# First phase of the trunk kernel: pinned Scalar and Vector order, weight and x loads issued ahead, sums of squares shared between two engines

A Trainium2 kernel in Tile, reviewed for correctness before it was run.

## The reference

~~~python
import jax, jax.numpy as jnp
from jax import lax
import numpy as np
D_MODEL = 1024
BATCH = 1
SEQ = 2048
DEPTH = 1
CHUNK = 64
Q_BLOCK = 2 * CHUNK
CONV_WIDTH = 31
D_CONV = D_MODEL // 2
SB_HEADS = 8
SB_HEAD_DIM = 64
D_SB = SB_HEADS * SB_HEAD_DIM
EPS = 1e-6
IN_SIZES = (2 * D_CONV, D_CONV, D_SB, D_SB, D_SB, D_SB, D_MODEL, D_MODEL)
D_IN = sum(IN_SIZES)
IN_SPLITS = tuple(int(i) for i in np.cumsum(IN_SIZES)[:-1])
kernel_name = "hybrid_conformer_conv_stickbreaking_gated"
def rms_norm(x, g):
    xf = x.astype(jnp.float32)
    y = xf * lax.rsqrt(jnp.mean(xf * xf, axis=-1, keepdims=True) + EPS)
    return (y * g.astype(jnp.float32)).astype(x.dtype)
def layer_norm(x, g, b):
    xf = x.astype(jnp.float32)
    mu = jnp.mean(xf, axis=-1, keepdims=True)
    xc = xf - mu
    var = jnp.mean(xc * xc, axis=-1, keepdims=True)
    y = xc * lax.rsqrt(var + EPS) * g.astype(jnp.float32) + b.astype(jnp.float32)
    return y.astype(x.dtype)
def conformer_conv_branch(glu_in, gate, w_dw, b_dw, ln_g, ln_b, w_proj):
    a, b = jnp.split(glu_in, 2, axis=-1)
    u = a * jax.nn.sigmoid(b)
    u = lax.conv_general_dilated(
        u, w_dw[:, None, :].astype(u.dtype), window_strides=(1,),
        padding=[(CONV_WIDTH - 1, 0)],
        dimension_numbers=("NWC", "WIO", "NWC"),
        feature_group_count=D_CONV) + b_dw
    u = layer_norm(u, ln_g, ln_b)
    u = jax.nn.silu(u) * jax.nn.silu(gate)
    return u @ w_proj
def stick_breaking_attention(q, k, v):
    scale = SB_HEAD_DIM ** -0.5
    seq = q.shape[1]
    outs = []
    for start in range(0, seq, Q_BLOCK):
        end = start + Q_BLOCK
        qb = q[:, start:end]
        kb = k[:, :end]
        vb = v[:, :end]
        z = jnp.einsum("bqhd,bkhd->bhqk", qb, kb,
                       preferred_element_type=jnp.float32) * scale
        t_idx = start + jnp.arange(Q_BLOCK)[:, None]
        s_idx = jnp.arange(end)[None, :]
        mask = s_idx < t_idx
        log_beta = jax.nn.log_sigmoid(z)
        log_1m_beta = jnp.where(mask, log_beta - z, 0.0)
        suffix = lax.cumsum(log_1m_beta, axis=3, reverse=True) - log_1m_beta
        weights = jnp.where(mask, jnp.exp(log_beta + suffix), 0.0)
        outs.append(jnp.einsum("bhqk,bkhd->bqhd", weights.astype(v.dtype), vb))
    return jnp.concatenate(outs, axis=1)
def head_rms_norm(x, g):
    xf = x.astype(jnp.float32)
    y = xf * lax.rsqrt(jnp.mean(xf * xf, axis=-1, keepdims=True) + EPS)
    return (y * g.astype(jnp.float32)).astype(x.dtype)
def setup_inputs(seed: int = 0) -> dict:
    key = jax.random.key(seed)
    ks = jax.random.split(key, 16)
    f32 = jnp.float32
    x = jax.random.normal(ks[0], (BATCH, SEQ, D_MODEL), f32)
    c = jax.random.normal(ks[1], (BATCH, D_MODEL), f32)
    w_ada = jax.random.normal(ks[2], (DEPTH, D_MODEL, 3 * D_MODEL), f32) * (0.1 * D_MODEL ** -0.5)
    b_small = 0.02 * jax.random.normal(ks[3], (DEPTH, 3 * D_MODEL), f32)
    b_ada = b_small + jnp.concatenate(
        [jnp.zeros((DEPTH, 2 * D_MODEL), f32), jnp.ones((DEPTH, D_MODEL), f32)], axis=-1)
    norm_g = 1.0 + 0.02 * jax.random.normal(ks[4], (DEPTH, D_MODEL), f32)
    w_in = jax.random.normal(ks[5], (DEPTH, D_MODEL, D_IN), f32) * D_MODEL ** -0.5
    q_gain = 1.0 + 0.02 * jax.random.normal(ks[6], (DEPTH, SB_HEAD_DIM), f32)
    k_gain = 1.0 + 0.02 * jax.random.normal(ks[7], (DEPTH, SB_HEAD_DIM), f32)
    w_dw = jax.random.normal(ks[8], (DEPTH, CONV_WIDTH, D_CONV), f32) * CONV_WIDTH ** -0.5
    b_dw = 0.02 * jax.random.normal(ks[9], (DEPTH, D_CONV), f32)
    ln_g = 1.0 + 0.02 * jax.random.normal(ks[10], (DEPTH, D_CONV), f32)
    ln_b = 0.02 * jax.random.normal(ks[11], (DEPTH, D_CONV), f32)
    w_conv_out = jax.random.normal(ks[12], (DEPTH, D_CONV, D_MODEL), f32) * D_CONV ** -0.5
    w_sb_out = jax.random.normal(ks[13], (DEPTH, D_SB, D_MODEL), f32) * D_SB ** -0.5
    w_out = jax.random.normal(ks[14], (DEPTH, D_MODEL, D_MODEL), f32) * D_MODEL ** -0.5
    return {"x": x, "c": c, "w_ada": w_ada, "b_ada": b_ada, "norm_g": norm_g, "w_in": w_in,
            "q_gain": q_gain, "k_gain": k_gain, "w_dw": w_dw, "b_dw": b_dw, "ln_g": ln_g,
            "ln_b": ln_b, "w_conv_out": w_conv_out, "w_sb_out": w_sb_out, "w_out": w_out}
def reference(x, c, w_ada, b_ada, norm_g, w_in, q_gain, k_gain, w_dw, b_dw, ln_g, ln_b,
              w_conv_out, w_sb_out, w_out):
    bsz, seq, _ = x.shape
    c_act = jax.nn.silu(c)
    for l in range(DEPTH):
        mod = c_act @ w_ada[l] + b_ada[l]
        shift, scale, gate = jnp.split(mod[:, None, :], 3, axis=-1)
        h = rms_norm(x, norm_g[l]) * (1.0 + scale) + shift
        u = h @ w_in[l]
        glu_in, gate_a, q, k, v, gate_b, m_a, m_b = jnp.split(u, IN_SPLITS, axis=-1)
        y_a = conformer_conv_branch(glu_in, gate_a, w_dw[l], b_dw[l], ln_g[l], ln_b[l], w_conv_out[l])
        q = head_rms_norm(q.reshape(bsz, seq, SB_HEADS, SB_HEAD_DIM), q_gain[l])
        k = head_rms_norm(k.reshape(bsz, seq, SB_HEADS, SB_HEAD_DIM), k_gain[l])
        v = v.reshape(bsz, seq, SB_HEADS, SB_HEAD_DIM)
        o = stick_breaking_attention(q, k, v).reshape(bsz, seq, D_SB)
        y_b = (o * jax.nn.silu(gate_b)) @ w_sb_out[l]
        y = jax.nn.sigmoid(m_a) * y_a + jax.nn.sigmoid(m_b) * y_b
        x = x + gate * (y @ w_out[l])
    return x
_drawn_inputs = setup_inputs
def setup_inputs(seed=0):
    import zlib
    import numpy as np
    out = dict(_drawn_inputs(seed))
    spreads = {}
    factors = {'norm_g': 6.537, 'q_gain': 8.0, 'k_gain': 8.0, 'b_dw': 7.866, 'ln_g': 8.0, 'ln_b': 8.0}
    for name, (base, spread) in spreads.items():
        noise = np.random.default_rng([zlib.crc32(name.encode()), seed]).standard_normal(out[name].shape)
        drawn = base * np.exp(spread * noise) if base else spread * noise
        out[name] = __import__('jax').numpy.asarray(drawn.astype(out[name].dtype))
    for name, factor in factors.items():
        out[name] = (out[name] * factor).astype(out[name].dtype)
    return out
~~~

## The kernel before

This version passed the check below.

Parts that the change does not touch are left out, as marked.

~~~python
from contextlib import ExitStack
import concourse.bass as bass
import concourse.tile as tile
from concourse import mybir
from concourse.masks import make_identity
from concourse._compat import with_exitstack
F32 = mybir.dt.float32
F32R = mybir.dt.float32r
BF16 = mybir.dt.bfloat16
I32 = mybir.dt.int32
AF = mybir.ActivationFunctionType
ALU = mybir.AluOpType
AX = mybir.AxisListType
PSUM = bass.MemoryType.PSUM
DRAM = bass.MemoryType.DRAM
P = 128
SEQ = 2048
D = 1024
KC = D // P
CH = 512
NCH = SEQ // CH
NTB = SEQ // P
DC = 512
JC = DC // P
CW = 31
NH = 8
HD = 64
EPS = 1e-6
MAGIC = 0x5F3759DF
NXT = 6
NWA = 4
RATE = 2.9
NEARLY = 3
HT = SEQ // 2
UW = HT + CW // 2 + 1
LATE = 600
B_GLU_A, B_GLU_B, B_GA = 0, 4, 8
B_GB, B_MA, B_MB = 24, 28, 36
def f(ap):
    return ap.bitcast(F32)
@with_exitstack
def trunk_kernel(
    ctx: ExitStack,
    tc: tile.TileContext,
    x_n: bass.AP,
    x_t: bass.AP,
    c: bass.AP,
    w_ada: bass.AP,
    b_ada: bass.AP,
    norm_g: bass.AP,
    w_in: bass.AP,
    w_qkv: bass.AP,
    q_gain: bass.AP,
    k_gain: bass.AP,
    w_dw: bass.AP,
    b_dw: bass.AP,
# ... lines 57 to 61 left out
):
    nc = tc.nc
    cp = ctx.enter_context(tc.tile_pool(name="cp", bufs=1))
    dp = ctx.enter_context(tc.tile_pool(name="dp", bufs=1, space=DRAM))
    def dram(name, shape, dt):
        return dp.tile(shape, dt, name=name, tag=name)
    def rsqrt(pool, v, n, tag, keep=lambda i: i):
        y = pool.tile([P, n], F32, tag=tag + "y", name=tag + "y")
        t = pool.tile([P, n], F32, tag=tag + "t", name=tag + "t")
        keep(nc.vector.tensor_scalar(
            out=y.bitcast(I32), in0=v.bitcast(I32), scalar1=-0.5, scalar2=MAGIC,
            op0=ALU.mult, op1=ALU.add))
        for _ in range(3):
            keep(nc.vector.scalar_tensor_tensor(out=t, in0=y, scalar=-0.5, in1=y,
                                                op0=ALU.mult, op1=ALU.mult))
            keep(nc.vector.tensor_tensor(out=t, in0=t, in1=v, op=ALU.mult))
            keep(nc.vector.scalar_tensor_tensor(out=y, in0=t, scalar=1.5, in1=y,
                                                op0=ALU.add, op1=ALU.mult))
        return y
    def split_into(src, hi, lo, lo_eng=None, queue=None):
        for o in range(0, 1024, CH):
            s = slice(o, o + CH)
            wl = wpa.tile([P, CH], F32, tag="wl", name="wl", bufs=2)
            (queue or nc.sync).dma_start(wl, src[:, s])
            nc.scalar.copy(out=hi[:, s], in_=wl)
            (lo_eng or nc.gpsimd).tensor_tensor(out=lo[:, s], in0=wl, in1=f(hi[:, s]),
                                                op=ALU.subtract)
    def load_piece(pool, src, lo_eng=None, queue=None):
        hi = pool.tile([P, 1024], F32R, tag="whi", name="whi")
        lo = pool.tile([P, 1024], F32R, tag="wlo", name="wlo")
        split_into(src, hi, lo, lo_eng, queue)
        return hi, lo
    pin = [False]
    def mm(*a, **k):
        i = nc.tensor.matmul(*a, **k)
        if pin[0]:
            tc.keep_in_program_order(i)
    def tr(*a):
        i = nc.tensor.transpose(*a)
        if pin[0]:
            tc.keep_in_program_order(i)
    def mm3(ps, whi, wlo, rhi, rlo, start, stop):
        mm(ps, whi, rhi, start=start, stop=False)
        mm(ps, whi, rlo, start=False, stop=False)
        mm(ps, wlo, rhi, start=False, stop=stop)
    def dense(ps, w, rhs, nk, k0=0):
        whi, wlo = w
        rhi, rlo = rhs
        for kc in range(nk):
            s = slice((k0 + kc) * P, (k0 + kc + 1) * P)
            mm3(ps, whi[:, s], wlo[:, s], rhi[kc], rlo[kc], kc == 0, kc == nk - 1)
    ident = cp.tile([P, P], F32, name="ident")
    make_identity(nc, ident)
    invc = cp.tile([P, 1], F32, name="invc")
# ... lines 116 to 126 left out
    wpa = ctx.enter_context(tc.tile_pool(name="wpa", bufs=2))
    hst = ExitStack()
    hp = hst.enter_context(tc.tile_pool(name="hp", bufs=1))
    hT_ = {}
    def h_tiles(pool, g):
        hT_[g] = tuple([pool.tile([P, CH], F32R, name=f"h{p}{kc}_{g}") for kc in range(KC)]
                       for p in ("hi", "lo"))
    def hT(g):
        return hT_[g]
    blocks = []
    for j in range(KC):
        blocks.append((B_MA + j, ma_d[j]))
        blocks.append((B_MB + j, mb_d[j]))
    ORDER = list(reversed(range(NCH)))
    for g in ORDER[:3]:
        h_tiles(hp, g)
    with ExitStack() as s1:
        sm = s1.enter_context(tc.tile_pool(name="sm1", reuse_waits="tile", bufs=2,
                                           side="right"))
        def load_const(ap, n, name):
            t = sm.tile([P, n], F32, name=name, bufs=1)
            nc.sync.dma_start(t, ap)
            return t
        npiece = [0]
        def piece(src):
            npiece[0] += 1
            return load_piece(wpb if npiece[0] % 3 == 0 else wpa, src)
        def nat_mm(ps, w2, b, half, i, kc, start, stop):
            rh, rl = hT(b)
            t = slice((2 * half + i) * P, (2 * half + i + 1) * P)
            w = slice((kc % 4) * 256, (kc % 4 + 1) * 256)
            wh, wl = w2[kc // 4][0][:, w], w2[kc // 4][1][:, w]
            mm(ps[:, i, :], rh[kc][:, t], wh, start=start, stop=False)
            mm(ps[:, i, :], rh[kc][:, t], wl, start=False, stop=False)
            mm(ps[:, i, :], rl[kc][:, t], wh, start=False, stop=stop)
        def nat_tile(pd, w2, b, half):
            ps = pd.tile([P, 2, 256], F32, tag="pd", name="pd")
            for i in range(2):
                for kc in range(KC):
                    nat_mm(ps, w2, b, half, i, kc, kc == 0, kc == KC - 1)
            return ps
        sq_ = ExitStack()
        qp = sq_.enter_context(tc.tile_pool(name="qp", reuse_waits="tile", bufs=1, side="right"))
        pd = sq_.enter_context(tc.tile_pool(name="pd1", reuse_waits="tile", bufs=5, space=PSUM))
        pt = sq_.enter_context(tc.tile_pool(name="pt1", reuse_waits="tile", bufs=3, space=PSUM))
        mod = sm.tile([P, 24], F32, name="mod", bufs=1)
        gate = cp.tile([P, KC], F32, name="gate")
        def mod_col(j, ca, wa):
            nc.sync.dma_start(wa, w_ada[j])
            return nc.vector.scalar_tensor_tensor(out=wa, in0=wa, scalar=1.0, in1=ca,
                                                  op0=ALU.mult, op1=ALU.mult,
                                                  accum_out=mod[:, j:j + 1])
# ... lines 179 to 181 left out
        def keep(i):
            return tc.keep_in_program_order(i) if pin[0] else i
        def later(n, fn):
            deferred.append([n, fn])
        def tick():
            for d in deferred:
# ... lines 188 to 195 left out
        def pump(n):
            with tc.high_priority(offset=-LATE):
                for _ in range(min(n, len(todo))):
                    todo.pop(0)()
        def qk_group(grp, isk, chunks, w2=None):
            w2 = w2 or [piece(w_qkv[grp, i]) for i in range(2)]
            h4 = (grp % 2) * 4
            dst = kst_d if isk else qst_d
            for b in chunks:
                ssq = sm.tile([P, 4, 4], F32, tag="ssq", name="ssq")
                qn = qp.tile([P, 4, 4, HD], F32, tag="qn", name="qn", bufs=2)
                pss = []
                for half in range(2):
                    ps = nat_tile(pd, w2, b, half)
                    pss.append(ps)
                    for i in range(2):
                        for h in range(4):
                            sq = qp.tile([P, HD], F32, tag="sqq", name="sqq", bufs=2)
                            nc.scalar.activation(
                                out=sq, in_=ps[:, i, h * HD:(h + 1) * HD], func=AF.Square,
                                accum_out=ssq[:, 2 * half + i, h:h + 1])
                    tick()
                later(1, lambda pss=pss, ssq=ssq, qn=qn: head_norm(pss, ssq, qn))
                for pr in range(2):
                    later(3 + pr, lambda qn=qn, b=b, pr=pr: transposed(qn, pr, dst, h4, b, isk))
        def head_norm(pss, ssq, qn):
            v = sm.tile([P, 16], F32, tag="qv", name="qv")
            keep(nc.vector.tensor_scalar(out=v, in0=ssq.rearrange("p t h -> p (t h)"),
                                         scalar1=1.0 / HD, scalar2=EPS,
                                         op0=ALU.mult, op1=ALU.add))
            r = rsqrt(sm, v, 16, "qr", keep=keep)
            for half in range(2):
                keep(nc.vector.tensor_tensor(
                    out=qn[:, 2 * half:2 * half + 2].rearrange("p t h d -> p (t h) d"),
                    in0=pss[half].rearrange("p t (h d) -> p (t h) d", h=4),
                    in1=r[:, 8 * half:8 * half + 8].unsqueeze(2).to_broadcast([P, 8, HD]),
                    op=ALU.mult))
        def transposed(qn, pr, dst, h4, b, isk, pool=None):
            ps = pt.tile([P, CH], F32, tag="pt", name="pt")
# ... lines 235 to 238 left out
            hi = (pool or cvp).tile([P, CH], F32R, tag="qhi", name="qhi", bufs=1)
            lo = (pool or cvp).tile([P, CH], F32R, tag="qlo", name="qlo", bufs=1)
            if isk:
                nc.scalar.mul(hi, ps, gain)
                nc.vector.scalar_tensor_tensor(out=lo, in0=ps, scalar=gain, in1=f(hi),
                                               op0=ALU.mult, op1=ALU.subtract)
            else:
                nc.scalar.copy(out=hi, in_=ps)
                nc.vector.tensor_tensor(out=lo, in0=ps, in1=f(hi), op=ALU.subtract)
            for i in range(2):
                hd = slice(i * HD, (i + 1) * HD)
                dd = dst[h4 + 2 * pr + i][b]
                nc.sync.dma_start(dd[0:HD], f(hi[hd]))
                nc.sync.dma_start(dd[HD:P], f(lo[hd]))
        def v_store(ps, st, h4, b, half):
            s4 = st.bitcast(F32R).rearrange("p (h t s d) -> p h t s d", h=4, t=2, s=2)
            pv = ps.rearrange("p t (h d) -> p h t d", h=4)
            nc.scalar.copy(out=s4[:, :, :, 0, :], in_=pv)
            nc.vector.tensor_tensor(out=s4[:, :, :, 1, :], in0=pv, in1=f(s4[:, :, :, 0, :]),
                                    op=ALU.subtract)
            s2 = st.rearrange("p (h t c) -> p h t c", h=4, t=2)
            for i in range(4):
                nc.sync.dma_start(vst_d[h4 + i][b][:, 2 * half:2 * half + 2, :], s2[:, i])
        def norm_at_once(pss, grp, b, pool):
            ssq = sm.tile([P, 4, 4], F32, tag="ssq", name="ssq")
            qn = qp.tile([P, 4, 4, HD], F32, tag="qn", name="qn", bufs=2)
            for half in range(2):
                sq = pool.tile([P, CH], F32, tag="sqv", name="sqv", bufs=1)
                nc.scalar.activation(out=sq, in_=pss[half].rearrange("p t c -> p (t c)"),
                                     func=AF.Square)
                nc.vector.tensor_reduce(
                    out=ssq[:, 2 * half:2 * half + 2].rearrange("p t h -> p (t h)"),
                    in_=sq.rearrange("p (n d) -> p n d", d=HD), axis=AX.X, op=ALU.add)
            head_norm(pss, ssq, qn)
            for pr in range(2):
                transposed(qn, pr, kst_d if grp >= 2 else qst_d, (grp % 2) * 4, b, grp >= 2, pool)
        a_s = sm.tile([P, KC], F32, name="a_s", bufs=1)
        b_s = sm.tile([P, KC], F32, name="b_s", bufs=1)
        def x_squares(tb0, n, pool, bufs):
            ss = pool.tile([P, n], F32, tag=f"ss{n}", name="ss")
            xs = []
            for i in range(n):
                xt = pool.tile([P, D], F32, tag="xt", name="xt", bufs=bufs)
                nc.sync.dma_start(xt, x_n[(tb0 + i) * P:(tb0 + i + 1) * P, :])
                sq = pool.tile([P, D], BF16, tag="sq", name="sq", bufs=1)
                nc.scalar.activation(out=sq, in_=xt, func=AF.Square, accum_out=ss[:, i:i + 1])
                xs.append(xt)
            return xs, ss, pool
        def x_scaled(xs, ss, pool, order=lambda i: i, act=False):
            n = len(xs)
            order(nc.vector.tensor_scalar(out=ss, in0=ss, scalar1=1.0 / D, scalar2=EPS,
                                          op0=ALU.mult, op1=ALU.add))
            r = rsqrt(pool, ss, n, f"nx{n}", order)
            for i in range(n):
                if act and i % 2:
                    nc.scalar.mul(xs[i], xs[i], r[:, i:i + 1])
                else:
                    order(nc.vector.tensor_scalar(out=xs[i], in0=xs[i], scalar1=r[:, i:i + 1],
                                                  scalar2=None, op0=ALU.mult))
            return xs
        def x_block(xs, kc):
            n = len(xs) * P
            ps = pt.tile([P, CH], F32, tag="pt", name="pt")
            for i, xt in enumerate(xs):
                tr(ps[:, i * P:(i + 1) * P], xt[:, kc * P:(kc + 1) * P], ident)
            return ps[:, :n]
        def modulate(src, hf, g, o, kc, act, lo_eng):
            t = slice(o, o + src.shape[1])
            hi, lo = (h[kc][:, t] for h in hT(g))
            a_, b_ = a_s[:, kc:kc + 1], b_s[:, kc:kc + 1]
            if act[0]:
                nc.scalar.activation(out=hf, in_=src, func=AF.Identity, scale=a_, bias=b_)
            else:
                nc.vector.tensor_scalar(out=hf, in0=src, scalar1=a_, scalar2=b_,
                                        op0=ALU.mult, op1=ALU.add)
            if act[1]:
                nc.scalar.copy(out=hi, in_=hf)
            else:
                nc.vector.tensor_copy(hi, hf)
            lo_eng.tensor_tensor(out=lo, in0=hf, in1=f(hi), op=ALU.subtract)
        def h_half(g, o, pool, bufs, on_dve):
            xs = x_scaled(*x_squares(4 * g + o, 2, pool, bufs))
            for kc in range(KC):
                hf = pool.tile([P, CH], F32, tag="hf", name="hf", bufs=6)[:, :2 * P]
                modulate(x_block(xs, kc), hf, g, o * P, kc, (1, 0),
                         nc.vector if kc in on_dve else nc.gpsimd)
        with tc.tile_pool(name="hx", reuse_waits="tile", bufs=1) as hx:
            g0 = ORDER[0]
            def hx_piece(src, tag, lo_eng=None, queue=None):
                hi = hx.tile([P, D], F32R, tag=tag, name="whx", bufs=4)
                lo = hx.tile([P, D], F32R, tag=tag, name="wlx", bufs=4)
                split_into(src, hi, lo, lo_eng, queue)
                return hi, lo
            crow = hx.tile([P, D], F32, tag="wa", name="crow", bufs=NWA)[0:1]
            nc.sync.dma_start(crow, c)
            one = sm.tile([1, 1], F32, name="one", bufs=1)
            nc.gpsimd.memset(one, 1.0)
            ca = hx.tile([P, D], F32, name="ca", bufs=1)
            xs, ss, _ = x_squares(4 * g0, 4, hx, NXT)
            for o in range(0, D, CH):
                s = slice(o, o + CH)
                ps = pt.tile([P, CH], F32, tag="pt", name="pc")
                mm(ps, one.to_broadcast([1, P]), crow[:, s], start=True, stop=True)
                nc.scalar.activation(out=ca[:, s], in_=ps, func=AF.Sigmoid)
                nc.vector.tensor_tensor(out=ca[:, s], in0=ps, in1=ca[:, s], op=ALU.mult)
            w2_q0, w2_q1 = [], []
            qk_ps = [[pd.tile([P, 2, 256], F32, tag="pd", name="pd") for _ in range(2)]
                     for _ in range(2)]
            for kc in range(KC):
                first_order = tc.keep_in_program_order if kc == 0 else lambda i: i
                for j in (8 + kc, kc):
                    first_order(
                        mod_col(j, ca, hx.tile([P, D], F32, tag="wa", name="wa", bufs=NWA)))
                if kc == 0:
                    x_scaled(xs, ss, hx, first_order, True)
                    ba = load_const(b_ada, 24, "ba")
                    ng = load_const(norm_g, KC, "ng")
                    ba1 = sm.tile([P, KC], F32, name="ba1", bufs=1)
                    nc.vector.scalar_tensor_tensor(out=ba1, in0=ba[:, KC:2 * KC], scalar=1.0,
                                                   in1=ng, op0=ALU.add, op1=ALU.mult)
                    gain = load_const(q_gain, 1, "gain")
                    gk = load_const(k_gain, 1, "gk")
                    nc.vector.tensor_tensor(out=gain, in0=gain, in1=gk, op=ALU.mult)
                if kc in (0, 2):
                    i = kc // 2
                    w2_q0.append(load_piece(wpa, w_qkv[0, i], nc.vector, nc.scalar))
                    w2_q1.append(hx_piece(w_qkv[1, i], "w1", nc.vector, nc.scalar))
                col = slice(kc, kc + 1)
                nc.scalar.activation(out=a_s[:, col], in_=mod[:, 8 + kc:9 + kc],
                                     func=AF.Identity, scale=ng[:, col], bias=ba1[:, col])
                nc.scalar.activation(out=b_s[:, col], in_=mod[:, col], func=AF.Identity,
                                     bias=ba[:, col])
                modulate(x_block(xs, kc), hx.tile([P, CH], F32, tag="hf", name="hf", bufs=6),
                         g0, 0, kc, (1, 1), nc.vector)
                for ps2, w2 in zip(qk_ps, (w2_q0, w2_q1)):
                    for half in range(2):
                        for i in range(2):
                            nat_mm(ps2[half], w2, g0, half, i, kc,
                                   kc == 0 and i == 0, kc == KC - 1 and i == 1)
            def first(grp, tag, lo_eng=None):
                w2 = [hx_piece(w_qkv[grp, i], tag, lo_eng) for i in range(2)]
                return [nat_tile(pd, w2, g0, half) for half in range(2)]
            norm_at_once(qk_ps[0], 0, g0, hx)
            k0 = first(2, "wa")
            h_half(ORDER[1], 0, hx, NXT, ())
            norm_at_once(qk_ps[1], 1, g0, hx)
            k1 = first(3, "w1")
            h_half(ORDER[1], 2, hx, NXT, ())
            norm_at_once(k0, 2, g0, hx)
            for grp, tag in ((4, "wa"), (5, "w1")):
                ps2 = first(grp, tag, nc.vector if grp == 4 else None)
                for half in range(2):
                    v_store(ps2[half], qp.tile([P, D], F32, tag="qn", name="st", bufs=2),
                            (grp % 2) * 4, g0, half)
                h_half(ORDER[2], 2 * (grp - 4), hx, NXT, (0, 4))
                if grp == 4:
                    norm_at_once(k1, 3, g0, hx)
        h0 = hst.enter_context(tc.tile_pool(name="h0", reuse_waits="tile", bufs=1))
        h_tiles(h0, ORDER[3])
        wpb = s1.enter_context(tc.tile_pool(name="wpb", reuse_waits="tile", bufs=1))
        with tc.tile_pool(name="hz", reuse_waits="tile", bufs=1) as hz:
            for o in (0, 2):
                h_half(ORDER[3], o, hz, 4, (6, 7))
            wdw = load_const(w_dw, JC * CW, "wdw")
            bdw = load_const(b_dw, JC, "bdw")
            lng = load_const(ln_g, JC, "lng")
            lnb = load_const(ln_b, JC, "lnb")
        with tc.tile_pool(name="cvp", reuse_waits="tile", bufs=2, side="right") as cvp:
            ca = cvp.tile([P, D], F32, tag="cc", name="ca", bufs=1)
            nc.sync.dma_start(ca, c.to_broadcast([P, D]))
            sg = cvp.tile([P, D], F32, tag="cb", name="cs", bufs=1)
            nc.scalar.activation(out=sg, in_=ca, func=AF.Sigmoid)
            nc.vector.tensor_tensor(out=ca, in0=ca, in1=sg, op=ALU.mult)
            w3 = wdw.rearrange("p (j k) -> p j k", k=CW)[:, :, 1:].rearrange(
                "p j (i t) -> p j i t", t=2)
            wsum = sm.tile([P, JC, CW // 2], F32, name="wsum", bufs=1)
            nc.vector.tensor_tensor(out=wsum, in0=w3[:, :, :, 0], in1=w3[:, :, :, 1], op=ALU.add)
            def conv(j, u):
# ... lines 417 to 419 left out
                def tap_w(f_, a):
                    k = CW - 1 - 2 * a - (f_ == "b")
                    if f_ == "c" and a < CW // 2:
                        return wsum[:, j, CW // 2 - 1 - a:CW // 2 - a]
                    return wdw[:, w0 + k:w0 + k + 1]
                def pre():
                    acc["v"] = cvp.tile([P, UW], F32, tag="v", name="v", bufs=1)
                    nc.vector.tensor_tensor(out=acc["v"][:, :UW - 1], in0=u0[:, 1:],
                                            in1=u1[:, :UW - 1], op=ALU.add)
                def tap(f_, a):
                    n = HT + (f_ == "a")
                    x = (u0 if f_ == "a" else u1 if f_ == "b" else acc["v"])[:, a:a + n]
                    if a == 0:
                        acc[f_] = cvp.tile([P, n], F32, tag="c" + f_, name="c" + f_, bufs=1)
                        keep(nc.vector.tensor_scalar(out=acc[f_], in0=x, scalar1=tap_w(f_, a),
                                                     scalar2=None, op0=ALU.mult))
                    else:
                        keep(nc.vector.scalar_tensor_tensor(
                            out=acc[f_], in0=x, scalar=tap_w(f_, a), in1=acc[f_],
                            op0=ALU.mult, op1=ALU.add))
                def odd(i):
                    if i == 0:
                        nc.vector.scalar_tensor_tensor(
                            out=acc["c"], in0=acc["c"], scalar=bdw[:, j:j + 1], in1=acc["b"],
                            op0=ALU.add, op1=ALU.subtract)
                    else:
                        nc.vector.tensor_tensor(out=acc["c"], in0=acc["c"],
                                                in1=acc["a"][:, 1:], op=ALU.subtract)
                        nc.sync.dma_start(cv_d[j][:, 1, :], acc["c"])
                def even():
                    nc.vector.scalar_tensor_tensor(
                        out=acc["b"], in0=acc["a"][:, :HT], scalar=bdw[:, j:j + 1],
                        in1=acc["b"], op0=ALU.add, op1=ALU.add)
                    nc.sync.dma_start(cv_d[j][:, 0, :], acc["b"])
                todo.append(pre)
                for a in range(CW // 2 + 1):
                    for f_ in "acb":
                        if f_ != "b" or a < CW // 2:
                            todo.append(lambda f_=f_, a=a: tap(f_, a))
                todo.append(lambda: odd(0))
                todo.append(even)
                todo.append(lambda: odd(1))
            def glu(j):
                u = cvp.tile([P, 2, UW], F32, tag="u", name="u", bufs=2)
                nc.gpsimd.memset(u[:, :, HT:], 0.0)
                def at_(g):
                    return u[:, :, g * CH // 2:(g + 1) * CH // 2].rearrange("p t m -> p m t")
                w = piece(w_in[B_GLU_B + j])
                for g in ORDER:
                    ps = pd.tile([P, CH], F32, tag="pd", name="pd")
                    dense(ps, w, hT(g), KC)
                    nc.scalar.activation(out=at_(g), in_=ps.rearrange("p (m t) -> p m t", t=2),
                                         func=AF.Sigmoid)
                    tick()
                w = piece(w_in[B_GLU_A + j])
                for g in ORDER:
                    ps = pd.tile([P, CH], F32, tag="pd", name="pd")
                    dense(ps, w, hT(g), KC)
                    nc.vector.tensor_tensor(out=at_(g), in0=ps.rearrange("p (m t) -> p m t", t=2),
                                            in1=at_(g), op=ALU.mult)
                    tick()
                conv(j, u)
            def silu_block(blk, dst, after=None):
                w = piece(w_in[blk])
                for g in range(NCH):
                    ps = pd.tile([P, CH], F32, tag="pd", name="pd")
                    dense(ps, w, hT(g), KC)
                    sg = cvp.tile([P, CH], F32, tag="sg", name="sg", bufs=1)
                    nc.scalar.activation(out=sg, in_=ps, func=AF.Sigmoid)
                    nc.vector.tensor_tensor(out=sg, in0=ps, in1=sg, op=ALU.mult)
                    nc.sync.dma_start(dst[g], sg)
                    tick()
            def v_block(grp):
                w2 = [piece(w_qkv[grp, i]) for i in range(2)]
                h4 = (grp % 2) * 4
                for b in ORDER[1:]:
                    for half in range(2):
                        ps = nat_tile(pd, w2, b, half)
                        v_store(ps, qp.tile([P, D], F32, tag="qn", name="st", bufs=2), h4, b,
                                half)
                        tick()
            qk_group(0, False, ORDER[1:], w2_q0)
            pin[0] = True
            for kc in range(KC):
                todo.append(lambda kc=kc: mod_col(
                    16 + kc, ca, qp.tile([P, D], F32, tag="qn", name="wa", bufs=2)))
            todo.append(lambda: nc.vector.tensor_tensor(
                out=gate, in0=mod[:, 16:24], in1=ba[:, 16:24], op=ALU.add))
            glu(0)
# ... lines 509 to 525 left out
        with ExitStack() as sl:
            vp = sl.enter_context(tc.tile_pool(name="vp", reuse_waits="tile", bufs=1,
                                               side="right"))
            lp = sl.enter_context(tc.tile_pool(name="lnp", reuse_waits="tile", bufs=1,
                                               side="right"))
            pd = sl.enter_context(tc.tile_pool(name="pd1b", reuse_waits="tile", bufs=5,
                                               space=PSUM))
            pm = sl.enter_context(tc.tile_pool(name="pm1", reuse_waits="tile", bufs=1,
                                               space=PSUM))
            ones = lp.tile([P, P], F32, name="ones")
            nc.gpsimd.memset(ones, 1.0)
            onesr = lp.tile([P, P], F32R, name="onesr")
            nc.vector.tensor_scalar(out=onesr, in0=ones, scalar1=1.0 / DC, scalar2=None,
                                    op0=ALU.mult)
            def ln_load(g):
                cs = slice(g * CH // 2, (g + 1) * CH // 2)
                cv = []
                for j in range(JC):
                    t = lp.tile([P, CH], F32, tag=f"cv{j}", name=f"cv{j}", bufs=2)
# ... lines 545 to 547 left out
            def presum(tiles):
                t1 = lp.tile([P, CH], F32, tag="t1", name="t1")
                t2 = lp.tile([P, CH], F32, tag="t2", name="t2")
# ... lines 551 to 554 left out
            def diag(cols):
                dg = lp.tile([P, 4, P], F32, tag="dg", name="dg", bufs=1)
# ... lines 557 to 560 left out
            def spread(dg):
                pb_ = pm.tile([P, CH], F32, tag="psb", name="psb")
# ... lines 563 to 566 left out
            def mean_in(cv):
                t1 = presum(cv)
                hl = lp.tile([P, 2, CH], F32R, tag="hl", name="hl")
# ... lines 570 to 573 left out
            def ln_all():
# ... lines 575 to 578 left out
                for n_, g in enumerate(ORDER):
                    mub = pm.tile([P, CH], F32, tag="psb", name="mub")
# ... lines 581 to 585 left out
                    for j in range(JC):
                        nc.vector.tensor_tensor(out=cv[j], in0=cv[j], in1=mub, op=ALU.subtract)
                        sq = lp.tile([P, CH], F32, tag=f"sq{j}", name=f"sq{j}")
# ... lines 589 to 594 left out
                    vs = pm.tile([P, 4], F32, tag="pst", name="pst")
                    for i in range(4):
                        mm(vs[:, i:i + 1], t1[:, i * P:(i + 1) * P], invc, start=True, stop=True)
                    va = sm.tile([P, 4], F32, tag="va", name="va")
# ... lines 599 to 605 left out
                    for j in range(JC):
# ... lines 607 to 611 left out
                        gt = lp.tile([P, CH], F32, tag="gt", name="gt")
                        nc.sync.dma_start(gt, ga_d[j][g])
                        sg = lp.tile([P, CH], F32, tag=f"sq{j}", name="lsg")
# ... lines 615 to 626 left out
            def v_group(grp):
                w2 = [piece(w_qkv[grp, i]) for i in range(2)]
                h4 = (grp % 2) * 4
                for b in ORDER[1:]:
                    for half in range(2):
                        ps = nat_tile(pd, w2, b, half)
                        v_store(ps, vp.tile([P, D], F32, tag="st", name="st", bufs=2), h4, b,
                                half)
                        next(ln, None)
            def gate_b(j):
                w = piece(w_in[B_GB + j])
                for g in ORDER:
                    ps = pd.tile([P, CH], F32, tag="pd", name="pd")
                    dense(ps, w, hT(g), KC)
                    sg = lp.tile([P, CH], F32, tag="vsg", name="vsg", bufs=2)
# ... lines 642 to 645 left out
            def merge_gate(blk, dst):
                w = piece(w_in[blk])
                for g in ORDER:
                    ps = pd.tile([P, CH], F32, tag="pd", name="pd")
                    dense(ps, w, hT(g), KC)
                    sg = lp.tile([P, CH], F32, tag="vsg", name="vsg", bufs=2)
# ... lines 652 to 662 left out
    with ExitStack() as s2:
        at = s2.enter_context(tc.tile_pool(name="at", reuse_waits="tile", bufs=1, side="right"))
        pd = s2.enter_context(tc.tile_pool(name="pd2", reuse_waits="tile", bufs=2, space=PSUM))
        pz = s2.enter_context(tc.tile_pool(name="pz", reuse_waits="tile", bufs=2, space=PSUM))
        pw = s2.enter_context(tc.tile_pool(name="pw", reuse_waits="tile", bufs=2, space=PSUM))
        pa = s2.enter_context(tc.tile_pool(name="pa", reuse_waits="tile", bufs=2, space=PSUM))
        sc = []
        for qb in range(4):
            sc.append(at.tile([P, CH + 1], F32, name=f"sc{qb}"))
            nc.vector.memset(sc[qb], 1.0)
        tri = at.tile([P, CH], BF16, name="tri")
# ... lines 674 to 676 left out
        def filler():
            rest = blocks[NEARLY:]
            nxt = load_piece(wpa, w_in[rest[0][0]])
            for i, (blk, dst) in enumerate(rest):
                whi, wlo = nxt
                for g in range(NCH):
                    ps = pd.tile([P, CH], F32, tag="pd", name="pd")
                    rhi, rlo = hT(g)
                    for kc in range(KC):
                        s = slice(kc * P, (kc + 1) * P)
                        mm3(ps, whi[:, s], wlo[:, s], rhi[kc], rlo[kc], kc == 0, kc == KC - 1)
                        if kc == KC - 1:
                            sg = at.tile([P, CH], F32, tag="fsg", name="fsg", bufs=2)
# ... lines 690 to 696 left out
        def load_q(h, rc):
            q1 = at.tile([P, CH], F32R, tag="q1", name="q1", bufs=2)
            q2 = at.tile([P, CH], F32R, tag="q2", name="q2", bufs=2)
# ... lines 700 to 703 left out
        def z_stage(h, rc, g, qb):
            diag = g == rc
            if qb == 0:
                if rc == 0:
                    kt[g] = at.tile([P, CH], F32R, tag=f"kt{g}", name=f"kt{g}")
                    nc.sync.dma_start(f(kt[g]), kst_d[h][g])
                    vt[g] = at.tile([P, 4, P], F32R, tag=f"vt{g}", name=f"vt{g}")
# ... lines 711 to 721 left out
            z = pz.tile([P, CH], F32, tag="z", name="z")
            mm(z[:, zlo:], q1[:, qs], kt[g][:, zlo:], start=True, stop=False)
            mm(z[:, zlo:], q2[:, qs], kt[g][:, zlo:], start=False, stop=True)
            w = at.tile([P, CH], F32, tag="w", name="w", bufs=7)
# ... lines 726 to 745 left out
        def av_stage(h, rc, g, kb, v_):
            diag = g == rc
            s_ = st[h, rc]
            if diag and kb == 3:
                s_["av"] = pa.tile([P, CH], F32, tag="av", name="av")
            av = s_["av"]
            n = (kb + 1) * P if diag else CH
            pT = pw.tile([P, CH], F32, tag="pT", name="pT")
# ... lines 754 to 756 left out
            thi = at.tile([P, CH], F32R, tag="thi", name="thi", bufs=2)
            tlo = at.tile([P, CH], F32R, tag="tlo", name="tlo", bufs=2)
# ... lines 759 to 766 left out
        def av_mm(h, rc, g, kb, v_, n, av, thi, tlo):
# ... lines 768 to 771 left out
            if g == NCH - 1 and kb == 0:
                lo_, hi_ = slice(0, HD), slice(HD, P)
                a, b = (lo_, hi_) if h % 2 == 0 else (hi_, lo_)
                oc = at.tile([P, CH], F32, tag="fsg", name="oc", bufs=2)
# ... lines 776 to 779 left out
        def resident(pool, src, name):
            hi = pool.tile([P, 1024], F32R, name=name + "h")
            lo = pool.tile([P, 1024], F32R, name=name + "l")
            split_into(src, hi, lo, nc.vector)
            return hi, lo
        def io(name):
            return yp.tile([P, CH], F32, tag="io", name=name, bufs=4)
# ... lines 787 to 789 left out
        def load_za(ch):
            z = []
            for kc in range(JC):
                t = yp.tile([P, 2, CH], F32R, tag=f"za{kc}", name=f"za{kc}")
# ... lines 794 to 798 left out
        def load_zb(ch):
            z = []
            for kc in range(JC):
                t = yp.tile([P, 2, CH], F32R, tag=f"zb{kc}", name=f"zb{kc}")
# ... lines 803 to 810 left out
        def y_tiles(ch, za, zb, psum, y):
            for j in range(KC):
# ... lines 813 to 833 left out
                hi = yp.tile([P, CH], F32R, tag=f"yh{j}", name=f"yh{j}")
                lo = yp.tile([P, CH], F32R, tag=f"yl{j}", name=f"yl{j}")
# ... lines 836 to 851 left out
        NF = (2 * KC - NEARLY) * NCH * KC
        LAST = 4 * len(units) - 18
        PRE = 14
        LAG = 5
# ... lines 856 to 864 left out
        psum = lambda n: pd.tile([P, CH], F32, tag="pd", name=n)
# ... lines 866 to 868 left out
        for n_, u in enumerate(units + [None]):
# ... lines 870 to 880 left out
            def others(q, half):
# ... lines 882 to 887 left out
                if q == LAST and not half:
                    hst.close()
                    wr = s3.enter_context(tc.tile_pool(name="wr", reuse_waits="tile", bufs=1))
                    yp = s3.enter_context(tc.tile_pool(name="yp", reuse_waits="tile", bufs=1))
# ... lines 892 to 927 left out
    with s3:
        wor = s3.enter_context(tc.tile_pool(name="wor", reuse_waits="tile", bufs=1, side="right"))
        pd = s3.enter_context(tc.tile_pool(name="pd3", reuse_waits="tile", bufs=2, space=PSUM))
        psum = lambda n: pd.tile([P, CH], F32, tag=n, name=n, bufs=4 if n == "po" else 2)
# ... lines 932 to 944 left out
def _layout(i):
    import numpy as np
    A = {k: np.asarray(v) for k, v in i.items()}
# ... lines 948 to 971 left out
def kernel(**inputs):
# ... lines 973 to 977 left out
    for name, a in _layout(inputs):
        arrays[f"in_{name}_dram"] = a
        args.append(nc.dram_tensor(f"in_{name}_dram", a.shape, mybir.dt.from_np(a.dtype),
                                   kind="ExternalInput").ap())
    args.append(nc.dram_tensor("out_0_dram", (KC, P, SEQ), F32, kind="ExternalOutput").ap())
# ... lines 983 to 988 left out
~~~

## The change

The change rewrites the opening of the kernel so that the first chunk's normalisation, modulation and q projections start sooner. Loads of `w_ada`, `x_n` and the next weight pieces are issued ahead of their use, and the first q weights are staged through the Scalar queue. Scalar and Vector instructions on the critical chain are held in program order through a small `Ordered` wrapper. Squares and row scaling of x are shared between Scalar and Vector, and the transposes of the next column block are issued before the matmuls of the current one.

~~~diff
--- before.py
+++ after.py
@@ -77,20 +77,20 @@
             keep(nc.vector.tensor_tensor(out=t, in0=t, in1=v, op=ALU.mult))
             keep(nc.vector.scalar_tensor_tensor(out=y, in0=t, scalar=1.5, in1=y,
                                                 op0=ALU.add, op1=ALU.mult))
         return y
-    def split_into(src, hi, lo, lo_eng=None, queue=None):
+    def split_into(src, hi, lo, lo_eng=None):
         for o in range(0, 1024, CH):
             s = slice(o, o + CH)
             wl = wpa.tile([P, CH], F32, tag="wl", name="wl", bufs=2)
-            (queue or nc.sync).dma_start(wl, src[:, s])
+            nc.sync.dma_start(wl, src[:, s])
             nc.scalar.copy(out=hi[:, s], in_=wl)
             (lo_eng or nc.gpsimd).tensor_tensor(out=lo[:, s], in0=wl, in1=f(hi[:, s]),
                                                 op=ALU.subtract)
-    def load_piece(pool, src, lo_eng=None, queue=None):
+    def load_piece(pool, src):
         hi = pool.tile([P, 1024], F32R, tag="whi", name="whi")
         lo = pool.tile([P, 1024], F32R, tag="wlo", name="wlo")
-        split_into(src, hi, lo, lo_eng, queue)
+        split_into(src, hi, lo)
         return hi, lo
     pin = [False]
     def mm(*a, **k):
         i = nc.tensor.matmul(*a, **k)
@@ -99,8 +99,14 @@
     def tr(*a):
         i = nc.tensor.transpose(*a)
         if pin[0]:
             tc.keep_in_program_order(i)
+    class Ordered:
+        def __init__(self, eng):
+            self.eng = eng
+        def __getattr__(self, name):
+            return lambda *a, **k: tc.keep_in_program_order(getattr(self.eng, name)(*a, **k))
+    act, dve = Ordered(nc.scalar), Ordered(nc.vector)
     def mm3(ps, whi, wlo, rhi, rlo, start, stop):
         mm(ps, whi, rhi, start=start, stop=False)
         mm(ps, whi, rlo, start=False, stop=False)
         mm(ps, wlo, rhi, start=False, stop=stop)
@@ -170,13 +176,14 @@
         pd = sq_.enter_context(tc.tile_pool(name="pd1", reuse_waits="tile", bufs=5, space=PSUM))
         pt = sq_.enter_context(tc.tile_pool(name="pt1", reuse_waits="tile", bufs=3, space=PSUM))
         mod = sm.tile([P, 24], F32, name="mod", bufs=1)
         gate = cp.tile([P, KC], F32, name="gate")
-        def mod_col(j, ca, wa):
-            nc.sync.dma_start(wa, w_ada[j])
-            return nc.vector.scalar_tensor_tensor(out=wa, in0=wa, scalar=1.0, in1=ca,
-                                                  op0=ALU.mult, op1=ALU.mult,
-                                                  accum_out=mod[:, j:j + 1])
+        def mod_col(j, ca, wa, eng=None):
+            if eng is None:
+                nc.sync.dma_start(wa, w_ada[j])
+            (eng or nc.vector).scalar_tensor_tensor(out=wa, in0=wa, scalar=1.0, in1=ca,
+                                                    op0=ALU.mult, op1=ALU.mult,
+                                                    accum_out=mod[:, j:j + 1])
         todo = []
         deferred = []
         credit = [0.0]
         def keep(i):
@@ -273,26 +280,25 @@
             for pr in range(2):
                 transposed(qn, pr, kst_d if grp >= 2 else qst_d, (grp % 2) * 4, b, grp >= 2, pool)
         a_s = sm.tile([P, KC], F32, name="a_s", bufs=1)
         b_s = sm.tile([P, KC], F32, name="b_s", bufs=1)
-        def x_squares(tb0, n, pool, bufs):
-            ss = pool.tile([P, n], F32, tag=f"ss{n}", name="ss")
+        def x_load(tb0, n, pool, bufs, order=lambda i: i):
             xs = []
             for i in range(n):
-                xt = pool.tile([P, D], F32, tag="xt", name="xt", bufs=bufs)
-                nc.sync.dma_start(xt, x_n[(tb0 + i) * P:(tb0 + i + 1) * P, :])
-                sq = pool.tile([P, D], BF16, tag="sq", name="sq", bufs=1)
-                nc.scalar.activation(out=sq, in_=xt, func=AF.Square, accum_out=ss[:, i:i + 1])
-                xs.append(xt)
-            return xs, ss, pool
-        def x_scaled(xs, ss, pool, order=lambda i: i, act=False):
+                xs.append(pool.tile([P, D], F32, tag="xt", name="xt", bufs=bufs))
+                order(nc.sync.dma_start(xs[i], x_n[(tb0 + i) * P:(tb0 + i + 1) * P, :]))
+            return xs
+        def x_square(xt, out, pool, order):
+            sq = pool.tile([P, D], BF16, tag="sq", name="sq", bufs=1)
+            order(nc.scalar.activation(out=sq, in_=xt, func=AF.Square, accum_out=out))
+        def x_scaled(xs, ss, pool, order=lambda i: i):
             n = len(xs)
             order(nc.vector.tensor_scalar(out=ss, in0=ss, scalar1=1.0 / D, scalar2=EPS,
                                           op0=ALU.mult, op1=ALU.add))
             r = rsqrt(pool, ss, n, f"nx{n}", order)
             for i in range(n):
-                if act and i % 2:
-                    nc.scalar.mul(xs[i], xs[i], r[:, i:i + 1])
+                if i % 2:
+                    order(nc.scalar.mul(xs[i], xs[i], r[:, i:i + 1]))
                 else:
                     order(nc.vector.tensor_scalar(out=xs[i], in0=xs[i], scalar1=r[:, i:i + 1],
                                                   scalar2=None, op0=ALU.mult))
             return xs
@@ -315,85 +321,147 @@
                 nc.scalar.copy(out=hi, in_=hf)
             else:
                 nc.vector.tensor_copy(hi, hf)
             lo_eng.tensor_tensor(out=lo, in0=hf, in1=f(hi), op=ALU.subtract)
-        def h_half(g, o, pool, bufs, on_dve):
-            xs = x_scaled(*x_squares(4 * g + o, 2, pool, bufs))
+        def h_half(g, o, pool, bufs, on_dve, xs=None):
+            order = tc.keep_in_program_order if xs else lambda i: i
+            xs = xs or x_load(4 * g + o, 2, pool, bufs)
+            ss = pool.tile([P, 2], F32, tag="ss2", name="ss")
+            for i in range(2):
+                x_square(xs[i], ss[:, i:i + 1], pool, order)
+            x_scaled(xs, ss, pool, order)
             for kc in range(KC):
                 hf = pool.tile([P, CH], F32, tag="hf", name="hf", bufs=6)[:, :2 * P]
                 modulate(x_block(xs, kc), hf, g, o * P, kc, (1, 0),
                          nc.vector if kc in on_dve else nc.gpsimd)
         with tc.tile_pool(name="hx", reuse_waits="tile", bufs=1) as hx:
             g0 = ORDER[0]
-            def hx_piece(src, tag, lo_eng=None, queue=None):
-                hi = hx.tile([P, D], F32R, tag=tag, name="whx", bufs=4)
-                lo = hx.tile([P, D], F32R, tag=tag, name="wlx", bufs=4)
-                split_into(src, hi, lo, lo_eng, queue)
+            def hx_tiles(tag):
+                return [hx.tile([P, D], F32R, tag=tag, name="whx", bufs=4) for _ in range(2)]
+            def hx_piece(src, tag):
+                hi, lo = hx_tiles(tag)
+                split_into(src, hi, lo)
                 return hi, lo
-            crow = hx.tile([P, D], F32, tag="wa", name="crow", bufs=NWA)[0:1]
-            nc.sync.dma_start(crow, c)
+            def hf_tile():
+                return hx.tile([P, CH], F32, tag="hf", name="hf", bufs=6)
+            def wa_load(j):
+                wa = hx.tile([P, D], F32, tag="wa", name="wa", bufs=NWA)
+                nc.sync.dma_start(wa, w_ada[j])
+                return wa
+            def staged(src, tile_):
+                w = []
+                for o in range(0, D, CH):
+                    w.append(tile_())
+                    act.dma_start(w[-1], src[:, o:o + CH])
+                return w
+            def wl_tile():
+                return wpa.tile([P, CH], F32, tag="wl", name="wl", bufs=2)
+            def cast(w, p):
+                for i in range(2):
+                    act.copy(out=p[0][:, i * CH:(i + 1) * CH], in_=w[i])
+            def rest(w, p):
+                for i in range(2):
+                    s = slice(i * CH, (i + 1) * CH)
+                    dve.tensor_tensor(out=p[1][:, s], in0=w[i], in1=f(p[0][:, s]),
+                                      op=ALU.subtract)
+            w2_q0 = [[wpa.tile([P, D], F32R, tag=t, name=t) for t in ("whi", "wlo")]
+                     for _ in range(2)]
+            w2_q1 = [hx_tiles("w1") for _ in range(2)]
+            crow = [hx.tile([P, CH], F32, tag="hf", name="crow", bufs=6)[0:1] for _ in range(2)]
+            for i in range(2):
+                nc.sync.dma_start(crow[i], c[:, i * CH:(i + 1) * CH])
             one = sm.tile([1, 1], F32, name="one", bufs=1)
             nc.gpsimd.memset(one, 1.0)
             ca = hx.tile([P, D], F32, name="ca", bufs=1)
-            xs, ss, _ = x_squares(4 * g0, 4, hx, NXT)
-            for o in range(0, D, CH):
-                s = slice(o, o + CH)
+            xs = x_load(4 * g0, 4, hx, NXT)
+            wa = [wa_load(j) for j in (8, 0)]
+            ba = load_const(b_ada, 24, "ba")
+            ng = load_const(norm_g, KC, "ng")
+            ss = hx.tile([P, 4], F32, tag="ss4", name="ss")
+            for i in range(2):
+                s = slice(i * CH, (i + 1) * CH)
                 ps = pt.tile([P, CH], F32, tag="pt", name="pc")
-                mm(ps, one.to_broadcast([1, P]), crow[:, s], start=True, stop=True)
-                nc.scalar.activation(out=ca[:, s], in_=ps, func=AF.Sigmoid)
-                nc.vector.tensor_tensor(out=ca[:, s], in0=ps, in1=ca[:, s], op=ALU.mult)
-            w2_q0, w2_q1 = [], []
+                mm(ps, one.to_broadcast([1, P]), crow[i], start=True, stop=True)
+                act.activation(out=ca[:, s], in_=ps, func=AF.Sigmoid)
+                dve.tensor_tensor(out=ca[:, s], in0=ps, in1=ca[:, s], op=ALU.mult)
+                for k in (2 * i, 2 * i + 1):
+                    sq = hf_tile().bitcast(BF16)
+                    if k % 2 == 0:
+                        act.activation(out=sq, in_=xs[k], func=AF.Square,
+                                       accum_out=ss[:, k:k + 1])
+                    else:
+                        dve.scalar_tensor_tensor(out=sq, in0=xs[k], scalar=1.0, in1=xs[k],
+                                                 op0=ALU.mult, op1=ALU.mult,
+                                                 accum_out=ss[:, k:k + 1])
+                if i == 0:
+                    wq = [staged(w_qkv[0, 0], wl_tile), staged(w_qkv[1, 0], hf_tile)]
+            x_scaled(xs, ss, hx, tc.keep_in_program_order)
+            ba1 = sm.tile([P, KC], F32, name="ba1", bufs=1)
+            dve.scalar_tensor_tensor(out=ba1, in0=ba[:, KC:2 * KC], scalar=1.0, in1=ng,
+                                     op0=ALU.add, op1=ALU.mult)
             qk_ps = [[pd.tile([P, 2, 256], F32, tag="pd", name="pd") for _ in range(2)]
                      for _ in range(2)]
+            xb = [x_block(xs, 0)]
             for kc in range(KC):
-                first_order = tc.keep_in_program_order if kc == 0 else lambda i: i
+                wa += [wa_load(j) for j in (9 + kc, 1 + kc) if kc + 1 < KC]
                 for j in (8 + kc, kc):
-                    first_order(
-                        mod_col(j, ca, hx.tile([P, D], F32, tag="wa", name="wa", bufs=NWA)))
+                    mod_col(j, ca, wa.pop(0), dve)
+                col = slice(kc, kc + 1)
                 if kc == 0:
-                    x_scaled(xs, ss, hx, first_order, True)
-                    ba = load_const(b_ada, 24, "ba")
-                    ng = load_const(norm_g, KC, "ng")
-                    ba1 = sm.tile([P, KC], F32, name="ba1", bufs=1)
-                    nc.vector.scalar_tensor_tensor(out=ba1, in0=ba[:, KC:2 * KC], scalar=1.0,
-                                                   in1=ng, op0=ALU.add, op1=ALU.mult)
-                    gain = load_const(q_gain, 1, "gain")
-                    gk = load_const(k_gain, 1, "gk")
-                    nc.vector.tensor_tensor(out=gain, in0=gain, in1=gk, op=ALU.mult)
+                    cast(wq[0], w2_q0[0])
+                act.activation(out=b_s[:, col], in_=mod[:, col], func=AF.Identity,
+                               bias=ba[:, col])
+                act.activation(out=a_s[:, col], in_=mod[:, 8 + kc:9 + kc],
+                               func=AF.Identity, scale=ng[:, col], bias=ba1[:, col])
+                hf = hf_tile()
+                act.activation(out=hf, in_=xb[kc], func=AF.Identity, scale=a_s[:, col],
+                               bias=b_s[:, col])
+                hi, lo = (h[kc] for h in hT(g0))
+                act.copy(out=hi, in_=hf)
+                if kc == 0:
+                    cast(wq[1], w2_q1[0])
+                    rest(wq[0], w2_q0[0])
+                dve.tensor_tensor(out=lo, in0=hf, in1=f(hi), op=ALU.subtract)
+                if kc == 0:
+                    rest(wq[1], w2_q1[0])
+                if kc in (1, 3):
+                    cast(wq, (w2_q0, w2_q1)[kc // 2][1])
+                    rest(wq, (w2_q0, w2_q1)[kc // 2][1])
                 if kc in (0, 2):
-                    i = kc // 2
-                    w2_q0.append(load_piece(wpa, w_qkv[0, i], nc.vector, nc.scalar))
-                    w2_q1.append(hx_piece(w_qkv[1, i], "w1", nc.vector, nc.scalar))
-                col = slice(kc, kc + 1)
-                nc.scalar.activation(out=a_s[:, col], in_=mod[:, 8 + kc:9 + kc],
-                                     func=AF.Identity, scale=ng[:, col], bias=ba1[:, col])
-                nc.scalar.activation(out=b_s[:, col], in_=mod[:, col], func=AF.Identity,
-                                     bias=ba[:, col])
-                modulate(x_block(xs, kc), hx.tile([P, CH], F32, tag="hf", name="hf", bufs=6),
-                         g0, 0, kc, (1, 1), nc.vector)
+                    wq = staged(w_qkv[kc // 2, 1], wl_tile)
+                if kc + 1 < KC:
+                    xb.append(x_block(xs, kc + 1))
                 for ps2, w2 in zip(qk_ps, (w2_q0, w2_q1)):
                     for half in range(2):
                         for i in range(2):
                             nat_mm(ps2[half], w2, g0, half, i, kc,
                                    kc == 0 and i == 0, kc == KC - 1 and i == 1)
-            def first(grp, tag, lo_eng=None):
-                w2 = [hx_piece(w_qkv[grp, i], tag, lo_eng) for i in range(2)]
+            gain = load_const(q_gain, 1, "gain")
+            gk = load_const(k_gain, 1, "gk")
+            dve.tensor_tensor(out=gain, in0=gain, in1=gk, op=ALU.mult)
+            def first(w2):
                 return [nat_tile(pd, w2, g0, half) for half in range(2)]
-            norm_at_once(qk_ps[0], 0, g0, hx)
-            k0 = first(2, "wa")
-            h_half(ORDER[1], 0, hx, NXT, ())
-            norm_at_once(qk_ps[1], 1, g0, hx)
-            k1 = first(3, "w1")
-            h_half(ORDER[1], 2, hx, NXT, ())
-            norm_at_once(k0, 2, g0, hx)
-            for grp, tag in ((4, "wa"), (5, "w1")):
-                ps2 = first(grp, tag, nc.vector if grp == 4 else None)
+            def first_v(ps2, grp):
                 for half in range(2):
                     v_store(ps2[half], qp.tile([P, D], F32, tag="qn", name="st", bufs=2),
                             (grp % 2) * 4, g0, half)
-                h_half(ORDER[2], 2 * (grp - 4), hx, NXT, (0, 4))
-                if grp == 4:
-                    norm_at_once(k1, 3, g0, hx)
+            w2_k0 = [hx_piece(w_qkv[2, i], "w1") for i in range(2)]
+            w2_k1 = [hx_piece(w_qkv[3, i], "wa") for i in range(2)]
+            xs = x_load(4 * ORDER[1], 2, hx, NXT, tc.keep_in_program_order)
+            norm_at_once(qk_ps[0], 0, g0, hx)
+            h_half(ORDER[1], 0, hx, NXT, (), xs)
+            k0 = first(w2_k0)
+            norm_at_once(qk_ps[1], 1, g0, hx)
+            w2_v0 = [hx_piece(w_qkv[4, i], "w1") for i in range(2)]
+            k1 = first(w2_k1)
+            h_half(ORDER[1], 2, hx, NXT, ())
+            norm_at_once(k0, 2, g0, hx)
+            first_v(first(w2_v0), 4)
+            w2_v1 = [hx_piece(w_qkv[5, i], "wa") for i in range(2)]
+            h_half(ORDER[2], 0, hx, NXT, (0, 4))
+            norm_at_once(k1, 3, g0, hx)
+            first_v(first(w2_v1), 5)
+            h_half(ORDER[2], 2, hx, NXT, (0, 4))
         h0 = hst.enter_context(tc.tile_pool(name="h0", reuse_waits="tile", bufs=1))
         h_tiles(h0, ORDER[3])
         wpb = s1.enter_context(tc.tile_pool(name="wpb", reuse_waits="tile", bufs=1))
         with tc.tile_pool(name="hz", reuse_waits="tile", bufs=1) as hz:
@@ -411,9 +479,9 @@
             nc.vector.tensor_tensor(out=ca, in0=ca, in1=sg, op=ALU.mult)
             w3 = wdw.rearrange("p (j k) -> p j k", k=CW)[:, :, 1:].rearrange(
                 "p j (i t) -> p j i t", t=2)
             wsum = sm.tile([P, JC, CW // 2], F32, name="wsum", bufs=1)
-            nc.vector.tensor_tensor(out=wsum, in0=w3[:, :, :, 0], in1=w3[:, :, :, 1], op=ALU.add)
+            dve.tensor_tensor(out=wsum, in0=w3[:, :, :, 0], in1=w3[:, :, :, 1], op=ALU.add)
             def conv(j, u):
                 w0 = j * CW
                 u0, u1 = u[:, 0, :], u[:, 1, :]
                 acc = {}
~~~

## The check

The check is the build for the chip, then a run in the instruction-level simulator with its race detector on. The run must end, and the outputs must be finite and agree with the reference within bounds. The ways it can end:

A. it passes
B. a data race: two accesses to the same memory (SBUF, PSUM or DRAM) that nothing orders, a PSUM bank conflict among them
C. a semaphore race: a wait that different increments can meet, or an increment or clear that is not ordered with a wait and can change what the wait sees
D. deadlock or hang: instructions wait on each other for ever, whether the build finds the cycle, the simulator stops, or the run times out
E. NaN or inf turns up in an output or on the way
F. wrong values: finite, but they differ from the reference by more than the check allows
G. a read of memory that was never written or still holds another tile's data, or an access out of bounds
H. the build refuses the kernel: no space, an operand or instruction that the hardware rules do not allow, or a check of the builder such as low-precision accumulation
I. the chip stops the program with an error

## The review, before the run

The main risk is a slot cycle, because many Scalar and Vector instructions, and DMAs on the Scalar queue, are now pinned. Pinning to program order can only deadlock if program order itself needs a slot that a later instruction frees. Each tag is counted on that basis.

**`hf`, 6 slots.** First writes run crow0, crow1, sq0, sq1, two staged halves of `w_qkv[1, 0]`, sq2, sq3, then one hf per `kc`.
- The seventh tile needs one slot free. By then crow0 has been read by `mm(ps, one.to_broadcast([1, P]), crow[i], ...)`, and sq0 and sq1 have no readers.
- The eighth can take crow1's slot or one of the sq slots.
- The staged pair is freed by `rest(wq[1], w2_q1[0])` inside `kc == 0`, before slot pressure returns. Safe.

**`wa`, 4 slots.** Tiles 8 and 0 are loaded first, and 9 and 1 at `kc == 0`.
- At `kc == 1`, tiles 10 and 2 reuse the slots of 8 and 0, already consumed by `mod_col`.
- The pop order 8, 0, 9, 1, … matches `for j in (8 + kc, kc)`, and `if kc + 1 < KC` stops at j = 15 and 7.
- `w2_k1` takes the four slots after the loop, and `w2_v1` follows `first(w2_k1)`. Safe.

**`w1`, 4 slots.** `w2_q1` fills them. `w2_k0` comes after the last q matmul and `w2_v0` after `first(w2_k0)`. Safe.

**`wl`, 2 slots.** The next `staged(w_qkv[kc // 2, 1], wl_tile)` waits for `rest` on Vector. That `rest` needs only the earlier `cast` on Scalar and no later Scalar instruction, so there is no cycle.

**`xt`, 6 slots.** Four tiles for `g0` plus two prefetched make exactly six. The next two reuse `g0` tiles after their transposes.

**PSUM.** `pd1` has 5 banks and `pt1` has 3, which makes 8.
- Four `qk_ps` tiles are live. `norm_at_once(qk_ps[0], ...)` precedes `first(w2_k0)`, so at most four stay live between groups.
- `pt` holds one block plus one ahead.
- Start and stop flags of the shared bank are unchanged: only `kc == 0 and i == 0` starts.

**Weights against matmuls.** `w2[0]` (hi and lo) is complete at `kc == 0`. `w_qkv[0, 1]` is cast at `kc == 1` and `w_qkv[1, 1]` at `kc == 3`. `nat_mm` first reads `w2[1]` at `kc == 4`. The index `(w2_q0, w2_q1)[kc // 2][1]` gives the right piece each time.

**Races.** Every buffer is a tile, so Tile orders each access. The two engines write different columns of `ss`, and `x_scaled` reads it after all four. Scalar and Vector also scale different `xs` tiles.

**Uninitialised reads.** Both halves of `ca` are written before the first `mod_col`. `ba1`, `ba` and `ng` precede their use. `gain` moves after the loop, but its first reader is the k norm. `sq` is never read.

**Python.** The parameter `act` of `modulate` shadows the wrapper harmlessly, and `rest` in `filler` is local. `(eng or nc.vector)` is safe because truth testing does not go through `__getattr__`. The later `mod_col` calls leave `eng` as `None` and still load their tile, and their return value is unused. `if xs` tests a list.

**SBUF.** Tags and slot counts in `hx` are those of the earlier version. `crow` only moves from `wa` to `hf`.

**Numerics.** The sum of squares on Vector uses the multiply-and-accumulate form already used for `mod`, with an fp32 `accum_out`. The Trainium skill's VectorE page gives fp32 internal compute, so the bf16 discard output should not touch the sum. Scaling odd x tiles on Scalar is an fp32 multiply.

**Least trust:** `sq = hf_tile().bitcast(BF16)`. It must turn 512 fp32 into 1024 bf16 elements to match `xs[k]`; the byte count is exact, 2 KiB each. The Vector form must also accept a bf16 output beside an fp32 accumulator; the Scalar form already did. If the builder dislikes either, it refuses. A lesser doubt is pinning DMAs with `keep_in_program_order`, so far shown only on compute instructions.

Chances: A 0.79, B 0.02, C 0.01, D 0.05, E 0.01, F 0.03, G 0.02, H 0.06, I 0.01.

Forecast: A

## The result

The version passed the check. It also gave the right result on a Trainium2 chip.

## Why

The run settles the outcome. The build found no slot cycle, the race detector found no unordered access, and the values agreed in the simulator and on a chip. Why it holds is read from the code, since no run with a part left out is shown.

**Staging on the Scalar queue.** This is the tightest place, because `staged` and `cast` both go through `act` and so keep their program order. Tag `wl` has two slots, and `staged(w_qkv[0, 0], wl_tile)` fills both. The other early weight goes elsewhere, in `staged(w_qkv[1, 0], hf_tile)`.

The next user of `wl` is `wq = staged(w_qkv[kc // 2, 1], wl_tile)` at `kc == 0`. In code it stands after `cast(wq[0], w2_q0[0])` and `rest(wq[0], w2_q0[0])`. It waits for that `rest` on Vector, which waits for its staged data, the earlier `cast` on Scalar and the Vector work before it, so every wait points backwards.

If the pin holds DMAs as it does compute, a small slip would have closed a cycle: staging `w_qkv[1, 0]` with `wl_tile` as well. Its first DMA would stand before the `cast` in Scalar's order and wait for a slot that only the later `rest` frees. That `rest` would wait for the `cast` behind the DMA (not run).

**Scalar against Vector in the column loop.** In trip `kc`, Scalar's `b_s` and `a_s` activations wait for Vector's two `mod_col` calls, which come first. Vector's `dve.tensor_tensor(out=lo, in0=hf, in1=f(hi), ...)` waits for Scalar's `act.copy(out=hi, in_=hf)`, also earlier in code. Neither pinned stream needs something that stands later in the other.

**Tag `hf`, six slots.** Two `crow`, two `sq` and two staged halves make six. The other two `sq` tiles can take slots whose last use is over, such as `crow[0]` after its matmul. At `kc == 0` the staged pair is still live, and the `hf` of that trip finds a free slot among the spent tiles.

**Tag `wa`, four slots.** Columns 8, 0, 9 and 1 fill it. At `kc == 1` columns 10 and 2 follow the `mod_col` calls that used 8 and 0. Two loads before the loop and fourteen in it match sixteen pops. Listing the pair as `(1 + kc, 9 + kc)` would have swapped shift and scale columns, giving finite wrong values (not run).

**Second weight halves.** `(w2_q0, w2_q1)[kc // 2][1]` is filled at `kc == 1` and `kc == 3`, and `w2[kc // 4]` first reaches index 1 at `kc == 4`. Filling one after the matmuls of trip 4 would have put their reads before the tile's first write (not run).

**PSUM.** Five `pd` banks and three `pt` banks make eight. The transposes issued ahead write `pt`, so they cannot disturb the accumulation groups open in `pd`. The Trainium skill's PSUM page confines the clearing of written-bits to the bank being written. `norm_at_once(qk_ps[0], ...)` comes before `first(w2_k0)`, so four `pd` tiles are live once `k0` is made.

**Vector sum of squares.** `hf_tile().bitcast(BF16)` turns 512 fp32 elements into 1024 bf16 ones, matching `xs[k]`. The output is never read; the sum goes to fp32 `ss`.

The evidence does not settle the exact meaning of `keep_in_program_order` for DMAs, which is not shown; only its acceptance here is. It also does not say whether the new order is faster.

## On a chip

A simulator pass leaves open the result on silicon. For this version the chip run shown gave the right result, so that is closed for its inputs. Speed on the chip rests on nothing shown.

## The review in hindsight

The forecast was right. The deciding step was the slot count under pinned order, above all "That `rest` needs only the earlier `cast` on Scalar and no later Scalar instruction, so there is no cycle." That names the kind of deadlock the new pins could make and closes it for `wl` by code order.

Two points were thin. The `wl` paragraph did not say why the other early weight goes through `hf_tile`, which is what keeps the two-slot tag clear of a cycle. The newly pinned `dve.tensor_tensor(out=wsum, ...)` was not mentioned at all. It is harmless by reading: its only input is `wdw`, whose load stands before it, and `wsum` has a slot of its own.

The two doubts it left open, the bf16 discard output on Vector and the pinned DMAs, were both accepted by the build and the run.

## What to carry to other kernels

When instructions and DMAs of one engine are pinned to program order, take each small tag in turn and check that whatever frees its slot stands earlier in code than the instruction that needs it, following the wait through the other engine and back. When loads are moved ahead of a loop, count the loads against the uses and match their order. When a buffer is filled in one trip and indexed in another, work out both trips as numbers.
